# A change to a kernel

A Trainium2 kernel in raw Bass. Each change is traced through the code before it is run; then its result is given, and at the end why.

## The inputs

From the reference program:

~~~python
D_MODEL = 1024
BATCH = 1
SEQ = 512
DEPTH = 2
CHUNK = 64
Q_BLOCK = 128
N_MIXERS = 2
DIFF_HEADS = 8
DIFF_HEAD_DIM = D_MODEL // (2 * DIFF_HEADS)
SB_HEADS = 16
SB_HEAD_DIM = D_MODEL // SB_HEADS
N_GROUPS = 4
EXPERTS_PER_GROUP = 8
N_EXPERTS = N_GROUPS * EXPERTS_PER_GROUP
TOP_K = 2
EXPERT_HIDDEN = D_MODEL // 2
MOE_BLOCK = 128
RMS_EPS = 1e-6
SUBLN_EPS = 1e-5
MEM_LEN = 256
EPS = 1e-6
GLA_HEADS = 4
GLA_DV = 96
GLA_DK = 48
GLA_QK = GLA_HEADS * GLA_DK
GLA_WIDTH = GLA_HEADS * GLA_DV
GLA_GATE_RANK = 16
GLA_TAU = 16.0
GLA_CHUNK = 64
CONV_WIDTH = 256
CONV_K = 3
MLA_HEADS = 6
MLA_NOPE = 64
MLA_ROPE = 32
MLA_V = 64
MLA_Q_RANK = 256
MLA_KV_RANK = 256
MLA_WIDTH = MLA_HEADS * MLA_V
ROPE_BASE = 10000.0
D_MIX = GLA_WIDTH + CONV_WIDTH + MLA_WIDTH
MEM_HEADS = 4
MEM_HEAD_DIM = 128
MEM_INNER = MEM_HEADS * MEM_HEAD_DIM
IN_WIDTH = sum(IN_SPLITS)
_drawn_inputs = setup_inputs
def setup_inputs(seed=0):
    out = dict(first_inputs(seed))
    for name, value in second_inputs(seed + 1).items():
        if name != "x":
            out[name + "_2"] = value
    return out
def setup_inputs(seed=0):
    import zlib
    import numpy as np
    out = dict(_drawn_inputs(seed))
    spreads = {}
    factors = {'norm1_g': 3.373,
     'diff_lambda_k1': 8.0,
     'diff_lambda_q2': 8.0,
     'diff_subln_g': 3.934,
     'router_group_b': 5.185,
     'router_expert_b': 3.932,
     'gla_b_gate_2': 8.0,
     'gla_norm_2': 5.772,
     'mla_q_norm_2': 8.0,
     'mla_kv_norm_2': 8.0,
     'norm_xattn_2': 8.0,
     'norm_mem_2': 8.0,
     'norm_final_2': 2.826}
    for name, (base, spread) in spreads.items():
        noise = np.random.default_rng([zlib.crc32(name.encode()), seed]).standard_normal(out[name].shape)
        drawn = base * np.exp(spread * noise) if base else spread * noise
        out[name] = __import__('jax').numpy.asarray(drawn.astype(out[name].dtype))
    for name, factor in factors.items():
        out[name] = (out[name] * factor).astype(out[name].dtype)
    return out
~~~

## The kernel

This version passes the check below. Parts that the changes do not touch are left out, as marked.

~~~python
import math
from contextlib import ExitStack
import numpy as np
import concourse.bass as bass
from concourse import mybir
F32 = mybir.dt.float32
F32R = mybir.dt.float32r
I32 = mybir.dt.int32
ALU = mybir.AluOpType
ACT = mybir.ActivationFunctionType
AX = mybir.AxisListType.X
P = 128
D = 1024
S = 512
T = S // P
KD = D // P
DEPTH = 2
BANK = 512
BANKS = 8
SLOTS = 4
SLOT = 4096
# ... lines 22 to 26 left out
HD = 64
GROUPS = 4
PER_GROUP = 8
EXPERTS = GROUPS * PER_GROUP
HIDDEN = 512
KH = HIDDEN // P
ROWS = 64
MORE_BLOCKS = 2 * S // ROWS
MAX_BLOCKS = EXPERTS + MORE_BLOCKS
MIN_PAIRS = EXPERTS // 2
MAX_PAIRS = MAX_BLOCKS // 2
TABLE = MAX_BLOCKS + 4
MEM = 256
MT = MEM // P
GH, GDK, GDV, CHUNK = 4, 48, 96, 64
GQK, GV = GH * GDK, GH * GDV
CW = 256
MH, NOPE, ROPE, MV = 6, 64, 32, 64
MQ = NOPE + ROPE
RANK = 256
XH, XD = 4, 128
# ... lines 48 to 88 left out
    at, n = {}, 0
    for name, a in parts.items():
        at[name] = (n, a.shape[1])
# ... lines 92 to 96 left out
        self.kind, self.arg, self.fill, self.load, self.turn, self.residual = kind, arg, fill, load, turn, residual
        self.scaled, self.grouped, self.tiles_before = scaled, grouped, tiles_before
        self.updates = updates
def attention_steps(heads, ahead, per_head):
    steps = heads * T
    order = [(what, 0) for what in per_head]
# ... lines 103 to 113 left out
    order = []
# ... lines 115 to 123 left out
    at, fills = 0, {}
# ... lines 125 to 142 left out
def gla_fill(stage, what, h, part=0):
# ... lines 144 to 154 left out
AHEAD = 2
UNSCALED = ("mix", "xattn")
MOD_CHUNKS = 4
MOD_GROUPS = DEPTH * 6 * D // (MOD_CHUNKS * BANK)
MOD_EVERY = 6
MOD_FROM = 4
# ... lines 161 to 166 stand in the diff
        kinds += [("mod", layer), ("norm", ("first1", layer)), ("qkv", layer),
# ... lines 168 to 173 left out
    for layer in range(DEPTH):
# ... lines 175 to 178 left out
    kinds += [("final", 1)]
    fills = {
        "mod": 1, "norm": KD, "qkv": 24, "diff": len(diff_fills()), "stick": 0, "otrans": KD,
# ... lines 182 to 188 stand in the diff
        "qkv": [T * j + T - 1 for j in range(3 * D // BANK)],
        "project": [project_fills()["chunk", j, T - 1] for j in range(len(IN_CHUNKS))], "latent_up": [2 * T - 1, 4 * T - 1],
        "mix_out": [6, 7], "xq": [XH - 1], "x_out": [7],
    }
    plan, last_reader, fill, seen, residual, updates, scaled, grouped, tiles = [], [], 0, {}, None, 0, 0, 0, 0
    for kind, arg in kinds:
        plan.append(Stage(kind, arg, fill, len(last_reader), seen.get(kind, 0), residual,
                          scaled, grouped, tiles, updates))
# ... lines 197 to 203 stand in the diff
        if kind == "memory":
            tiles += MT
        seen[kind] = seen.get(kind, 0) + 1
        if (kind, arg) == ("mod", 1):
            continue
        for r in readers.get(kind, []):
# ... lines 210 to 216 stand in the diff
    return plan, last_reader
def build_program(nc, x, c, norm1_g, norm2_g, ada_w, ada_b, diff_w_in, diff_w_out,
# ... lines 219 to 226 left out
    plan, last_reader = plan_stages()
    ctx = ExitStack()
    with ctx:
        def sbuf(name, shape, dtype=F32):
            return ctx.enter_context(nc.sbuf_tensor(name, shape, dtype))
        def semaphore(name):
            return ctx.enter_context(nc.semaphore(name))
# ... lines 234 to 237 left out
        XN, XN_R = twofold("normed_by_token", [P, T, D])
        HT, HT_R = twofold("normed_by_feature", [P, KD, S])
        BIGA, BIGA_R = twofold("projections", [P, T * 3136])
        RING, RING_R = twofold("weight_ring", [P, SLOTS, SLOT])
        X = sbuf("residual", [P, T, D])
        GB = sbuf("gates", [P, 2, D])
        SCR, SCR_R = twofold("scratch", [P, 6144])
# ... lines 245 to 247 left out
        PS = ctx.enter_context(nc.psum_tensor("banks", [P, BANKS, BANK], F32))
# ... lines 249 to 255 left out
        ident = const("ident")
        ones = const("ones")
        SUMSQ = sbuf("sum_of_squares", [P, 32])
        RSTD = sbuf("reciprocal_rms", [P, 32])
# ... lines 260 to 270 left out
        WTS = sbuf("expert_weights", [P, 2, T])
        TABI = sbuf("slot_table", [P, 2, TABLE], I32)
        CTRL = sbuf("block_experts", [1, MAX_BLOCKS + 8], I32)
# ... lines 274 to 284 left out
        at = table_at["alibi"][0]
# ... lines 286 to 288 left out
        mod_d = nc.dram_tensor("modulation", [DEPTH, 6 * D], F32, kind="Internal").ap()
        y_d = nc.dram_tensor("y_rows", [2 * S, D], F32, kind="Internal").ap()
# ... lines 291 to 298 left out
        def full_wait(eng, n):
            eng.wait_ge(bank_full[n % BANKS], n // BANKS + 1)
        def drained_wait(eng, n):
            eng.wait_ge(bank_drained[n % BANKS], n // BANKS + 1)
        def free_wait(eng, n):
            if n >= BANKS:
                eng.wait_ge(bank_drained[n % BANKS], n // BANKS)
        def loaded_wait(eng, u):
            eng.wait_ge(slot_loaded[u % SLOTS], 16 * (u // SLOTS + 1))
        def bank(n):
            return PS[:, n % BANKS, :]
        def slot(u, width, k=KD):
            return RING[:, u % SLOTS, 0:k * width].rearrange("p (k n) -> p k n", k=k)
        def residual_wait(eng, stage, t=None):
            if stage.residual is None:
# ... lines 314 to 320 stand in the diff
                    drained_wait(eng, n + 2 * tile)
                    drained_wait(eng, n + 2 * tile + 1)
        residual_written = semaphore("residual_written")
        act_prepared = semaphore("act_prepared")
        dve_prepared = semaphore("dve_prepared")
        sumsq_ready = semaphore("sumsq_ready")
        rstd_ready = semaphore("rstd_ready")
        xn_ready = semaphore("xn_ready")
# ... lines 329 to 332 left out
        mod_columns_in = semaphore("mod_columns_in")
        mod_gates_in = semaphore("mod_gates_in")
# ... lines 335 to 363 left out
        experts_over = semaphore("experts_over")
        expert_banks_over = semaphore("expert_banks_over")
# ... lines 366 to 372 stand in the diff
        mixer_up = semaphore("mixer_up")
# ... lines 374 to 387 left out
        PARTS = 6
# ... lines 389 to 414 left out
        YB = SCR[:, 1536:2048]
        GE = SCR[:, 2048:2304]
        GR = SCR[:, 2304:2560]
        Y2 = [XN, HT.rearrange("p (t a) n -> p t (a n)", t=T)]
# ... lines 419 to 427 left out
        MEM_W = [BIGA[:, SLOT * n:SLOT * (n + 1)].rearrange("p (k n) -> p k n", k=KD) for n in range(2)]
        MEMT = BIGA[:, 8192:10240].rearrange("p (t n) -> p t n", t=MT)
        MEM_OUT = BIGA[:, 8192:10240]
        MEM_K = MEM_OUT[:, 0:XH * MEM].rearrange("p (h s) -> p h s", h=XH)
        MEM_V = MEM_OUT[:, XH * MEM:].rearrange("p (t n) -> p t n", t=MT)
        MEMHT = BIGA[:, 10240:12288].rearrange("p (k s) -> p k s", k=KD)
# ... lines 434 to 490 left out
        ROUTE = {}
        at = 0
        for name, dims in (("logits", (T, 36)), ("gmax", (T,)), ("gshift", (T, 4)), ("gexp", (T, 4)), ("gsum", (T,)),
# ... lines 494 to 498 left out
                           ("count", (32,)), ("nblocks", (32,)), ("upto", (32,)), ("first", (32,)), ("over", (T, 32)),
# ... lines 500 to 506 stand in the diff
                v = v.rearrange("p (a b) -> p a b", a=dims[0])
            if len(dims) == 3:
# ... lines 509 to 515 stand in the diff
        HALF_ROWS = [slice(HD * m, HD * m + OUTS) for m in range(2)]
        def gains(stage):
            which, layer = stage.arg
# ... lines 519 to 523 left out
        def lane_columns(stage, k):
            if stage.arg[0] == "first2":
                h, j = divmod(k, KD // 2)
                return slice(BANK * h + j, BANK * (h + 1), KD // 2)
            return slice(k, D, KD)
# ... lines 529 to 533 left out
        def group_stored(eng, g):
            eng.wait_ge(mod_stored[g % 2], 16 * (g // 2 + 1))
# ... lines 536 to 585 left out
        def unit_width(stage, i):
            return BANK
        def rounded_slot(u, width):
            return RING_R[:, (u % SLOTS) * SLOT:(u % SLOTS) * SLOT + KD * width].rearrange("p (k n) -> p k n", k=KD)
# ... lines 590 to 595 stand in the diff
        @block.sync
        def _(sp):
# ... lines 598 to 606 left out
            def load_early(stage, units):
                for i in units:
                    width, k, src = whole_loads(stage)[i]
                    u = stage.load + 2 * i
                    full_wait(sp, last_reader[u - SLOTS])
                    sp.dma_start(slot(u, width, k), src).then_inc(slot_loaded[u % SLOTS], 16)
                    loaded_early.add(u)
            for stage in plan:
                layer = stage.arg
                def modulation_columns(layer, quarters):
                    for q, part in quarters:
                        columns, row = MODC[:, q, :], mod_d[layer, part * D:(part + 1) * D]
                        if q < 2:
                            sp.dma_start(columns, row.rearrange("(p k) -> p k", p=P)).then_inc(mod_columns_in, 16)
# ... lines 621 to 634 stand in the diff
                    residual_wait(sp, stage)
                    modulation_gates(1)
                if stage.kind == "attn_out":
                    if layer:
                        drained_wait(sp, plan[[p.kind for p in plan].index("route")].fill)
                    by_lane = RW.rearrange("p (h k) n -> p h k n", h=2)
                    with nc.allow_non_contiguous_dma(reason="narrow router weights"):
                        for h in range(2):
                            rows = slice(BANK * h, BANK * (h + 1))
                            sp.dma_start(by_lane[:, h, :, 0:GROUPS], router_group_w[layer][rows].rearrange("(p k) n -> p k n", p=P)).then_inc(router_in, 16)
                            sp.dma_start(by_lane[:, h, :, GROUPS:], router_expert_w[layer][rows].rearrange("(p k) n -> p k n", p=P)).then_inc(router_in, 16)
                    sp.dma_start(RB[:, 0:GROUPS], router_group_b[layer].partition_broadcast(P)).then_inc(router_in, 16)
# ... lines 647 to 653 stand in the diff
                    if stage.arg == 1:
                        for t in range(T):
                            sp.wait_ge(residual_written, stage.updates + t + 1)
                            sp.dma_start(out[0].rearrange("(t p) n -> p t n", p=P)[:, t, :], X[:, t, :]).then_inc(stored, 16)
# ... lines 658 to 709 left out
                if stage.kind == "experts":
# ... lines 711 to 720 left out
                    for n in range(2 * PARTS):
# ... lines 722 to 724 left out
                        if n == 2 * SLOTS:
                            normed = stage_of("norm", ("first2", layer))
                            for t in range(T):
                                sp.wait_ge(xn_ready, normed.tiles_before + t + 1)
                                sp.dma_start(xn_d[t * P:(t + 1) * P, :], XN[:, t, :]).then_inc(xn_stored, 16)
                            full_wait(sp, stage_of("route", layer).fill)
                            drained_wait(sp, stage_of("route", layer).fill)
                        if n == 2 * SLOTS + 2:
                            sp.wait_ge(xn_stored, 16 * T * (layer + 1))
                        sp.dma_start(part_at(n, 4 if n % PARTS < 4 else 2), expert_parts(n // PARTS)[n % PARTS]).then_inc(s.loaded[n], 16)
                    sp.wait_ge(blocks_ready, layer + 1)
                    later_pairs = sp.value_load(CTRL[0:1, MAX_BLOCKS + 1:MAX_BLOCKS + 2], min_val=MIN_PAIRS - 1, max_val=MAX_PAIRS - 1)
                    with sp.Fori(0, later_pairs) as b:
                        for i in range(2):
                            e = sp.value_load(CTRL[0:1, bass.ds(2 * b + (i + 3), 1)], min_val=0, max_val=EXPERTS - 1)
# ... lines 740 to 746 stand in the diff
                last.then_inc(bank_full[n % BANKS], 1)
            pe.wait_ge(inputs_in, 16 * N_FIRST)
            for stage in plan:
# ... lines 750 to 762 left out
                def logit_products(route, m):
                    n = route.fill
                    if m == 0:
                        free_wait(pe, n)
                        pe.wait_ge(router_in, 96 * (route.arg + 1))
                    for k in (2 * m, 2 * m + 1):
                        drained_wait(pe, n - KD + k)
                    for k in (2 * m, 2 * m + 1):
                        last = pe.matmul(bank(n)[HALF_ROWS[k % 2], :], RW[:, k, :], HT[:, k, :], start=m == 0, stop=m == KD // 2 - 1, skip_group_check=True)
# ... lines 772 to 777 stand in the diff
                            pe.wait_ge(dve_prepared, 1)
                            mod_bias(plan[0].fill, 0)
# ... lines 780 to 783 left out
                        free_wait(pe, n)
                        for t in range(tiles):
                            if k == 0 and stage.arg[0] in UNSCALED:
                                residual_wait(pe, stage, t)
                            elif k == 0:
                                pe.wait_ge(xn_ready, stage.tiles_before + t + 1)
# ... lines 790 to 797 stand in the diff
                    return rounded_slot(u0 + 2 * i + 1, unit_width(stage, i)), rounded_slot(u0 + 2 * i, unit_width(stage, i))
# ... lines 799 to 801 left out
                def split_fill(n, out_ap, left, right):
                    free_wait(pe, n)
# ... lines 804 to 822 left out
                if stage.kind == "xq":
                    w = slot(u0, BANK)
                    loaded_wait(pe, u0)
                    for j in range(XH):
                        n = f0 + j
                        free_wait(pe, n)
                        for k in range(KD):
                            if j == 0:
                                drained_wait(pe, f0 - KD + k)
# ... lines 832 to 849 stand in the diff
                        fill_done(last, n)
                if stage.kind == "diff":
# ... lines 852 to 854 left out
                    for what, s in diff_order():
# ... lines 856 to 870 left out
                        rows = slice(i * P, (i + 1) * P)
# ... lines 872 to 957 left out
                if stage.kind == "route":
# ... lines 959 to 976 left out
                    for m in range(KD // 2):
                        n = f0 + 3 + m
                        free_wait(pe, n)
                        for k in (2 * m, 2 * m + 1):
                            for t in range(MT):
                                at = MEM * (k % 2) + t * P
# ... lines 983 to 990 left out
                if stage.kind == "experts":
# ... lines 992 to 998 left out
                    pe.wait_ge(blocks_ready, layer + 1)
# ... lines 1000 to 1006 stand in the diff
                                h = n % 2
                                w = PART_AT[PARTS * i + n].rearrange("p (k n) -> p k n", k=4)
                                pe.wait_ge(s.loaded[PARTS * i + n], 16 * b + 16)
# ... lines 1010 to 1022 left out
                            pe.wait_ge(s.y_out, 2 * b + (i + 1))
                            for h in range(2):
                                w = PART_AT[PARTS * i + 4 + h].rearrange("p (k n) -> p k n", k=2)
                                pe.wait_ge(s.loaded[PARTS * i + 4 + h], 16 * b + 16)
                                for j in range(2):
                                    for half in range(2):
# ... lines 1029 to 1034 stand in the diff
                    def rank_turns(n):
                        free_wait(pe, n)
# ... lines 1037 to 1203 left out
        def _(act):
            own = [0]
            def settle(instruction):
                own[0] += 1
                instruction.then_inc(act_done, 1)
                act.wait_ge(act_done, own[0])
            def drained(instruction, n):
                instruction.then_inc(bank_drained[n % BANKS], 1)
# ... lines 1212 to 1220 left out
            def unit_high(stage, i):
                if i == stage.units:
                    return
                u, width = stage.load + 2 * i, unit_width(stage, i)
                loaded_wait(act, u)
                if u + 1 >= SLOTS:
                    full_wait(act, last_reader[u + 1 - SLOTS])
                act.copy(rounded_slot(u + 1, width), slot(u, width)).then_inc(slot_loaded[(u + 1) % SLOTS], 16)
# ... lines 1229 to 1246 left out
            for stage in plan:
# ... lines 1248 to 1251 left out
                def squares(stage):
# ... lines 1253 to 1266 stand in the diff
                    act.wait_ge(memory_in, 48 * (layer + 1))
                    for t in range(MT):
                        last = act.activation(MEMHT[:, 4 * t:4 * t + 4, :].rearrange("p k s -> p (k s)"), MEMT[:, t, :], ACT.Square,
                                              accum_out=SUMSQ[:, MEM_AT + t:MEM_AT + t + 1])
                    last.then_inc(sumsq_ready, 1)
                if stage.kind == "final" or stage.kind == "norm" and stage.arg[0] not in UNSCALED:
                    squares(stage)
                if stage.kind == "final" and layer == 0:
# ... lines 1275 to 1281 stand in the diff
                    if stage.arg == ("first1", 0):
# ... lines 1283 to 1399 left out
                if stage.kind == "experts":
                    s = blocks[layer]
# ... lines 1402 to 1430 stand in the diff
                        for n in [made["chunk", m, t] for m in chunks for t in range(T)] + [made[what] for what in also]:
# ... lines 1432 to 1538 left out
        def _(pool):
            own = [0]
            def settle(instruction):
                own[0] += 1
                instruction.then_inc(pool_done, 1)
                pool.wait_ge(pool_done, own[0])
            def rstd(n, width, eps, ready, at=0):
                settle(pool.tensor_scalar(RSTD[:, at:at + n], SUMSQ[:, at:at + n], 1.0 / width, eps, ALU.mult, ALU.add))
                pool.tensor_tensor(RSTD[:, at:at + n], RSTD[:, at:at + n], const("minus_half")[:, 0:n], ALU.pow).then_inc(ready, 1)
            def store_group(g):
                layer, cols = mod_group(g)
                pool.dma_start(mod_d[layer, cols].rearrange("(j n) -> j n", j=MOD_CHUNKS), MOD_ROW[g % 2][0:P:32, :]).then_inc(mod_stored[g % 2], 16)
            pool.wait_ge(inputs_in, 16 * N_FIRST)
            for stage in plan:
                layer = stage.arg
# ... lines 1554 to 1560 stand in the diff
                        own[0] += 1
                        pool.wait_ge(pool_done, own[0])
                        pool.tensor_scalar(QUERY_SCALE, RSTD[:, 0:T], XD ** -0.5, None, ALU.mult).then_inc(rstd_ready, 1)
# ... lines 1564 to 1638 left out
        def _(dve):
            own = [0]
            def settle(instruction):
                own[0] += 1
                instruction.then_inc(dve_done, 1)
                dve.wait_ge(dve_done, own[0])
            def drained(instruction, n):
                instruction.then_inc(bank_drained[n % BANKS], 1)
            def unit_low_half(stage, i):
                if i == stage.units:
                    return
                u, width = stage.load + 2 * i, unit_width(stage, i)
                loaded_wait(dve, u + 1)
                dve.tensor_tensor(rounded_slot(u, width), slot(u, width), rounded_slot(u + 1, width).bitcast(F32), ALU.subtract).then_inc(unit_low, 1)
# ... lines 1653 to 1665 left out
            settle(dve.tensor_tensor(CCOL[:, 2, :], CCOL[:, 3, :], CCOL[:, 0, :], ALU.mult))
# ... lines 1667 to 1672 stand in the diff
                if stage.kind == "mod" and layer == 1:
                    dve.wait_ge(mod_columns_in, 128)
                    shift_and_gain(1, 0)
                    settle(shift_and_gain(1, 2))
                if stage.kind == "norm" and stage.arg == ("first2", 0):
                    dve.wait_ge(mod_columns_in, 64)
# ... lines 1679 to 1687 stand in the diff
                    product = product_after(stage)
# ... lines 1689 to 1695 stand in the diff
                        shift_and_gain(0, 0).then_inc(dve_prepared, 1)
                        dve.wait_ge(dve_prepared, 2)
                    for k in range(1, KD, 2):
# ... lines 1699 to 1703 left out
                        else:
                            drained(dve.tensor_scalar(dst, src_ap, gain[:, k:k + 1], shift[:, k:k + 1], ALU.mult, ALU.add), n)
# ... lines 1706 to 1712 stand in the diff
                        dve.scalar_tensor_tensor(X[:, t, :], X[:, t, :], RSTD[:, t:t + 1], GB[:, 0, :], ALU.mult, ALU.mult).then_inc(residual_written, 1)
                if stage.kind == "qkv" and layer == 0:
# ... lines 1715 to 1800 left out
                if stage.kind in ("otrans", "mtrans", "xtrans"):
                    order = turn_order(stage)
                    for i in range(1, len(order), 2):
# ... lines 1804 to 1809 left out
                        if product_after(stage):
                            chunk_low_half(product_after(stage), order[i - 1], i - 1)
                            chunk_low_half(product_after(stage), c, i)
                    if stage.kind == "otrans":
# ... lines 1814 to 1820 stand in the diff
                            cols = slice(half * BANK, (half + 1) * BANK)
                            full_wait(dve, n)
                            if stage.kind == "attn_out":
                                gated_y = SCR[:, 5120 + half * BANK:5120 + (half + 1) * BANK]
# ... lines 1825 to 1835 stand in the diff
                        return v.to_broadcast([P, T, n])
# ... lines 1837 to 1843 left out
                    drained(dve.tensor_copy(RT("by_feature")[HALF_ROWS[1], :], bank(f0)[HALF_ROWS[1], :]), f0)
# ... lines 1845 to 1928 left out
                if stage.kind == "experts":
# ... lines 1930 to 1934 left out
                    n_pairs = dve.value_load(CTRL[0:1, 0:1], min_val=MIN_PAIRS, max_val=MAX_PAIRS)
# ... lines 1936 to 1939 left out
                    with dve.Fori(0, n_pairs) as b:
                        for i in range(2):
# ... lines 1942 to 1946 left out
                            dve.tensor_tensor(GR, GR, PS[:, 1, 0:HIDDEN // 2], ALU.mult).then_inc(s.silu_steps, 1)
                            dve.wait_ge(s.silu_steps, 6 * b + (3 * i + 3))
                            dve.wait_ge(s.used, 2 * PARTS * b + (PARTS * i + 4))
                            dve.tensor_tensor(HID, GR, PS[:, 2, 0:HIDDEN // 2], ALU.mult).then_inc(s.hidden, 1)
                            dve.wait_ge(s.rows_turned, 2 * b + (i + 2))
# ... lines 1952 to 1966 stand in the diff
                    settle(last)
# ... lines 1968 to 2192 left out
~~~

## The check

Each version is built for the chip and then run in the instruction-level simulator with its race detector on. The run must end, and the outputs must be finite and agree with the reference within bounds. A version can fail by a data race, a semaphore race, a deadlock, NaN or inf, wrong values, a read of memory that it has not written, or a refusal by the build. The simulator fills memory that was never written with NaN and refuses most reads of bytes that still belong to an earlier tile.

## Change 1, to the kernel above

~~~diff
--- before.py
+++ after.py
@@ -161,6 +161,8 @@
 N_FIRST = 4
 N_MIXER = 7
 N_LATE = 2 + 4 + 9
+def by_tile(kind, arg):
+    return (kind, arg) in (("norm", ("first1", 1)), ("final", 0)) or kind == "norm" and arg[0] == "first2"
 def plan_stages():
     kinds = []
     for layer in range(DEPTH):
@@ -182,7 +184,7 @@
         "attn_out": 8, "memory": 0, "route": 4 + KD // 2, "experts": 0, "combine": 0, "final": 0,
         "project": len(project_fills()), "latent_up": 4 * T, "latent": MH * (2 + 3 * T),
         "gla": GH * 6, "conv": 2, "mtrans": KD, "mix_out": 8,
-        "xq": XH, "xkv": XH + MT, "xattn": 3 * XH * T, "xtrans": XH, "x_out": 8,
+        "xq": XH, "xkv": MT, "xattn": 3 * XH * T, "xtrans": XH, "x_out": 8,
     }
     readers = {
         "diff": [diff_fills()["mod", g] for g in range(1, MOD_GROUPS) for _ in range(MOD_CHUNKS)], "attn_out": [6, 7],
@@ -197,7 +199,7 @@
         plan[-1].units = UNITS.get((kind, arg), 0)
         plan[-1].units_before = sum(stage.units for stage in plan[:-1])
         plan[-1].splits_before = KD * sum(stage.units > 0 for stage in plan[:-1])
-        scaled += kind in ("norm", "memory", "final")
+        scaled += T if by_tile(kind, arg) else kind in ("norm", "memory", "final")
         grouped += (kind in ("otrans", "latent_up")) + GH * (kind == "gla")
         if kind == "norm" and arg[0] not in UNSCALED:
             tiles += T
@@ -210,7 +212,9 @@
             last_reader += [fill + r] * (2 if (kind, arg) in UNITS else 1)
         if kind in ("attn_out", "mix_out", "x_out"):
             residual = ("fills", fill)
-        if kind in ("combine", "final"):
+        if (kind, arg) == ("final", 0):
+            residual = ("finals", T)
+        elif kind in ("combine", "final"):
             updates += T
             residual = ("updates", updates)
         fill += fills[kind]
@@ -314,7 +318,9 @@
                 return
             how, n = stage.residual
             tiles = range(T) if t is None else [t]
-            if how == "updates":
+            if how == "finals":
+                eng.wait_ge(final_written, tiles[-1] + 1)
+            elif how == "updates":
                 eng.wait_ge(residual_written, n - T + 1 + tiles[-1])
             else:
                 for tile in tiles:
@@ -366,7 +372,8 @@
         memory_in = semaphore("memory_in")
         memory_stored = semaphore("memory_stored")
         rows_back = [semaphore(f"rows_back{t}") for t in range(T)]
-        weighted = semaphore("weighted")
+        final_written = semaphore("final_written")
+        memory_keys_full = semaphore("memory_keys_full")
         gain_in = semaphore("gain_in")
         mixer_in = semaphore("mixer_in")
         tail_split = semaphore("tail_split")
@@ -500,7 +507,7 @@
                            ("place", (T, 32)), ("blockof", (T, 32)), ("picked", (T, 32)), ("places_of", (2, T)),
                            ("blocks_of", (2, T)), ("places", (2 * T, P)), ("blocks", (2 * T, TABLE)), ("empty", (TABLE,)),
                            ("target", (TABLE,)), ("source", (TABLE,)), ("past", (MORE_BLOCKS, 32)), ("expert", (MORE_BLOCKS,)),
-                           ("pairs", (1,)), ("by_feature", (S,))):
+                           ("pairs", (1,))):
             size = math.prod(dims)
             v = SCR[:, at:at + size]
             if len(dims) == 2:
@@ -509,7 +516,8 @@
                 v = v.rearrange("p (a b c) -> p a b c", a=dims[0], b=dims[1])
             ROUTE[name] = v
             at += size
-        assert at <= 6144
+        assert at <= 4096
+        ROUTE["by_feature"] = SCR[:, 4096:4096 + S]
         def RT(name):
             return ROUTE[name]
         OUTS = GROUPS + EXPERTS
@@ -590,6 +598,13 @@
         def product_after(stage, steps=1):
             after = [p for p in plan[plan.index(stage):] if p.kind != "memory"][steps]
             return after if after.units else None
+        KEYS_AFTER = MIN_PAIRS // 4
+        KEY_BANKS = PS[:, 5:7, :].rearrange("p b n -> p (b n)")
+        G2 = GB[:, 1, 0:BANK]
+        def next_product(stage):
+            return next(p for p in plan[plan.index(stage):] if p.units)
+        def next_normed(stage):
+            return next(p for p in plan[plan.index(stage):] if by_tile(p.kind, p.arg))
         def stage_of(kind, layer):
             return next(stage for stage in plan if (stage.kind, stage.arg) == (kind, layer))
         block = ctx.enter_context(nc.Block())
@@ -621,14 +636,16 @@
                         else:
                             sp.dma_start(columns.rearrange("p (h k) -> p h k", h=2), row.rearrange("(h p k) -> p h k", h=2, p=P)).then_inc(mod_columns_in, 16)
                 def modulation_gates(layer):
-                    for which, part in enumerate((2, 5)):
-                        sp.dma_start(GB[:, which, :], mod_d[layer, part * D:(part + 1) * D].partition_broadcast(P)).then_inc(mod_gates_in, 16)
+                    sp.dma_start(GB[:, 0, :], mod_d[layer, 2 * D:3 * D].partition_broadcast(P)).then_inc(mod_gates_in, 16)
+                    for h in range(2):
+                        rows = slice(ROWS * h, ROWS * (h + 1))
+                        sp.dma_start(G2[rows, :], mod_d[layer, 5 * D + BANK * h:5 * D + BANK * (h + 1)].partition_broadcast(ROWS)).then_inc(mod_gates_in, 16)
                 if stage.kind == "mod" and layer == 0:
                     bias_row(0)
                     for i in range(MOD_CHUNKS):
                         sp.dma_start(FIRST_ADA[i], ada_rows(0, i)).then_inc(first_ada_in[i], 16)
                 if stage.kind == "mod" and layer == 1:
-                    load_early(stage_of("qkv", 1), range(2))
+                    load_early(stage_of("qkv", 1), [1])
                     for g in range(3, MOD_GROUPS):
                         group_stored(sp, g)
                     modulation_columns(1, ((0, 0), (1, 1), (2, 3), (3, 4)))
@@ -647,7 +664,7 @@
                     sp.dma_start(RB[:, GROUPS:], router_expert_b[layer].rearrange("g e -> (g e)").partition_broadcast(P)).then_inc(router_in, 16)
                 if stage.kind == "final" and stage.arg == 0:
                     sp.dma_start(GB[:, 0, :], final_norm_g.partition_broadcast(P)).then_inc(gain_in, 16)
-                    load_early(stage_of("project", 0), range(2))
+                    load_early(stage_of("project", 0), [1])
                 if stage.kind == "final" and stage.arg == 1:
                     residual_wait(sp, stage)
                     sp.dma_start(GB[:, 0, :], norm_final_2.partition_broadcast(P)).then_inc(gain_in, 16)
@@ -740,7 +757,14 @@
                             for n, src in enumerate(expert_parts(e)):
                                 sp.wait_ge(s.used, 2 * PARTS * b + (PARTS * i + n + 1))
                                 sp.dma_start(part_at(PARTS * i + n, 4 if n < 4 else 2), src).then_inc(s.loaded[PARTS * i + n], 16)
+                    product = next_product(stage)
+                    sp.wait_ge(s.used, 2 * PARTS * later_pairs + (product.load % SLOTS + 1) * 2)
+                    load_early(product, [0])
                     sp.wait_ge(expert_banks_over, 2 * (layer + 1))
+                    sp.wait_ge(experts_over, layer + 1)
+                    for t in range(T):
+                        for j in range(2):
+                            sp.dma_start(Y2[j][:, t, :], y_d[j * S + t * P:j * S + (t + 1) * P, :]).then_inc(rows_back[t], 16)
         @block.tensor
         def _(pe):
             def fill_done(last, n):
@@ -772,6 +796,24 @@
                     return last
                 if stage.kind == "norm":
                     _, tiles, _, _ = gains(stage)
+                    if by_tile(stage.kind, stage.arg) or stage.arg == ("mix", 0):
+                        rows = X if stage.arg[0] in UNSCALED else XN
+                        early = range(KD - 2)
+                        order = [(t, k) for chunks in (early, range(KD - 2, KD)) for t in range(T - 1) for k in chunks]
+                        for t, k in order + [(T - 1, k) for k in range(KD)]:
+                            n = f0 + k
+                            if k == 0 and stage.arg[0] in UNSCALED:
+                                residual_wait(pe, stage, t)
+                            elif k == 0:
+                                pe.wait_ge(xn_ready, stage.tiles_before + t + 1)
+                            if t == 0:
+                                free_wait(pe, n)
+                            last = pe.transpose(bank(n)[:, t * P:(t + 1) * P], rows[:, t, lane_columns(stage, k)], ident)
+                            if t == T - 1:
+                                fill_done(last, n)
+                                if stage.arg[0] == "first2" and k % 2 and k > 1:
+                                    logit_products(stage_of("route", stage.arg[1]), k // 2 - 1)
+                        continue
                     for k in range(KD):
                         n = f0 + k
                         if stage.arg == ("first1", 0) and k == KD - 1:
@@ -790,8 +832,6 @@
                             rows = X if stage.arg[0] in UNSCALED else XN
                             last = pe.transpose(bank(n)[:, t * P:(t + 1) * P], rows[:, t, lane_columns(stage, k)], ident)
                         fill_done(last, n)
-                        if stage.arg[0] == "first2" and k % 2 and k > 1:
-                            logit_products(stage_of("route", stage.arg[1]), k // 2 - 1)
                 def unit_ready(i):
                     loaded_wait(pe, u0 + 2 * i + 1)
                     pe.wait_ge(unit_low, stage.units_before + i + 1)
@@ -832,18 +872,8 @@
                             last = pe.matmul(bank(n), w[:, k, j * P:(j + 1) * P], HT[:, k, :], start=k == 0, stop=k == KD - 1)
                         fill_done(last, n)
                 if stage.kind == "xkv":
-                    turned_at = f0 - 1 - KD // 2
-                    pe.wait_ge(memory_in, 48 * (layer + 1))
-                    for j in range(XH):
-                        n = f0 + j
-                        free_wait(pe, n)
-                        for k in range(KD):
-                            if j == 0 and k % 2 == 0:
-                                drained_wait(pe, turned_at + k // 2)
-                            last = pe.matmul(bank(n)[:, 0:MEM], MEM_W[0][:, k, j * P:(j + 1) * P], MEMHT[:, k, :], start=k == 0, stop=k == KD - 1)
-                        fill_done(last, n)
                     for t in range(MT):
-                        n = f0 + XH + t
+                        n = f0 + t
                         free_wait(pe, n)
                         for k in range(KD):
                             last = pe.matmul(bank(n), MEMHT[:, k, t * P:(t + 1) * P], MEM_W[1][:, k, :], start=k == 0, stop=k == KD - 1)
@@ -1000,7 +1030,7 @@
                     n_pairs = pe.value_load(CTRL[0:1, 0:1], min_val=MIN_PAIRS, max_val=MAX_PAIRS)
                     pe.wait_ge(s.gathered, 16)
                     rows_by_feature()
-                    with pe.Fori(0, n_pairs) as b:
+                    def pair(b):
                         for i in range(2):
                             pe.wait_ge(s.rows_ready, 2 * b + (i + 1))
                             for n in range(4):
@@ -1029,6 +1059,19 @@
                                         last = pe.matmul(PS[ROWS * half:ROWS * (half + 1), 4, :], HIDT[:, j, h, :], w[:, j, BANK * half:BANK * (half + 1)],
                                                          start=h == 0 and j == 0, stop=h == 1 and j == 1, skip_group_check=True)
                                 last.then_inc(s.used, 1)
+                    def memory_keys():
+                        for m in range(KD // 2):
+                            drained_wait(pe, f0 - 1 - KD // 2 + m)
+                        pe.wait_ge(memory_in, 48 * (layer + 1))
+                        for j in range(XH):
+                            for k in range(KD):
+                                last = pe.matmul(KEY_BANKS[:, MEM * j:MEM * (j + 1)], MEM_W[0][:, k, j * P:(j + 1) * P], MEMHT[:, k, :], start=k == 0, stop=k == KD - 1)
+                        last.then_inc(memory_keys_full, 1)
+                    with pe.Fori(0, KEYS_AFTER) as b:
+                        pair(b)
+                    memory_keys()
+                    with pe.Fori(KEYS_AFTER, n_pairs) as b:
+                        pair(b)
                     pe.wait_ge(expert_banks_over, 2 * (layer + 1))
                 if stage.kind == "project":
                     made = {what: f0 + n for what, n in project_fills().items()}
@@ -1253,14 +1296,17 @@
                     for t in range(T):
                         residual_wait(act, stage, t)
                         last = act.activation(XN[:, t, :], X[:, t, :], ACT.Square, accum_out=SUMSQ[:, t:t + 1])
-                    last.then_inc(sumsq_ready, 1)
+                        if by_tile(stage.kind, stage.arg):
+                            last.then_inc(sumsq_ready, 1)
+                    if not by_tile(stage.kind, stage.arg):
+                        last.then_inc(sumsq_ready, 1)
                 def memory_out():
                     before = [p for p in plan[:plan.index(stage)] if p.kind == "xkv"][-1]
                     for t in range(MT):
-                        n = before.fill + XH + t
+                        n = before.fill + t
                         full_wait(act, n)
                         drained(act.copy(MEM_V[:, t, :], bank(n)), n)
-                    for n in range(before.fill, before.fill + XH + MT):
+                    for n in range(before.fill, before.fill + MT):
                         drained_wait(act, n)
                     act.dma_start(memory_d[before.arg], MEM_OUT).then_inc(memory_stored, 16)
                 if stage.kind == "memory":
@@ -1275,7 +1321,7 @@
                     memory_out()
                 if stage.kind == "norm":
                     _, tiles, gain, shift = gains(stage)
-                    if product_after(stage):
+                    if product_after(stage) and stage.arg not in (("first1", 1), ("mix", 0)):
                         unit_high(product_after(stage), 0)
                     if stage.arg == ("first1", 1):
                         memory_out()
@@ -1402,29 +1448,22 @@
                     act.wait_ge(blocks_ready, layer + 1)
                     n_pairs = act.value_load(CTRL[0:1, 0:1], min_val=MIN_PAIRS, max_val=MAX_PAIRS)
                     act.sem_inc(s.y_out, 1)
-                    with act.Fori(0, n_pairs) as b:
+                    def pair(b):
                         for i in range(2):
                             act.wait_ge(s.used, 2 * PARTS * b + (PARTS * i + 2))
                             act.activation(GE, PS[:, 1, 0:HIDDEN // 2], ACT.Exp, scale=-1.0).then_inc(s.gate_exp, 1)
                             act.wait_ge(s.hidden_turned, 2 * b + (i + 1))
                             act.copy(HIDT.rearrange("p j h s -> p (j h s)"), PS[:, 3, 0:2 * P]).then_inc(s.hidden_ready, 1)
-                            act.wait_ge(s.used, 2 * PARTS * b + (PARTS * i + 6))
-                            act.wait_ge(s.y_free, 2 * b + (i + 1))
-                            act.copy(YB, PS[:, 4, :]).then_inc(s.y_out, 1)
+                    with act.Fori(0, KEYS_AFTER) as b:
+                        pair(b)
+                    act.wait_ge(memory_keys_full, layer + 1)
+                    act.copy(MEM_OUT[:, 0:XH * MEM], KEY_BANKS)
+                    with act.Fori(KEYS_AFTER, n_pairs) as b:
+                        pair(b)
                     act.drain().then_inc(expert_banks_over, 1)
                 if stage.kind == "combine":
                     act.wait_ge(expert_banks_over, 2 * (layer + 1))
-                    act.wait_ge(experts_over, layer + 1)
-                    for t in range(T):
-                        for j in range(2):
-                            act.dma_start(Y2[j][:, t, :], y_d[j * S + t * P:j * S + (t + 1) * P, :]).then_inc(rows_back[t], 16)
-                    for t in range(T):
-                        act.wait_ge(rows_back[t], 32 * (layer + 1))
-                        act.mul(Y2[0][:, t, :], Y2[0][:, t, :], WTS[:, 0, t:t + 1]).then_inc(weighted, 1)
-                    before = plan[plan.index(stage) - 1]
-                    for j in range(XH):
-                        full_wait(act, before.fill + j)
-                        drained(act.copy(MEM_K[:, j, :], bank(before.fill + j)[:, 0:MEM]), before.fill + j)
+                    unit_high(next_product(stage), 0)
                 if stage.kind == "project":
                     made = {what: f0 + n for what, n in project_fills().items()}
                     def silu(at, width, chunks, also=()):
@@ -1554,7 +1593,11 @@
                 if stage.kind == "memory":
                     pool.wait_ge(sumsq_ready, stage.scaled + 1)
                     rstd(MT, D, 1e-6, rstd_ready, MEM_AT)
-                if stage.kind in ("norm", "final"):
+                if by_tile(stage.kind, stage.arg):
+                    for t in range(T):
+                        pool.wait_ge(sumsq_ready, stage.scaled + t + 1)
+                        rstd(1, D, 1e-6, rstd_ready, t)
+                elif stage.kind in ("norm", "final"):
                     pool.wait_ge(sumsq_ready, stage.scaled + 1)
                     if stage.kind == "norm" and stage.arg[0] == "xattn":
                         rstd(T, D, 1e-6, pool_done)
@@ -1667,6 +1710,13 @@
             dve.tensor_copy(CB, CCOL[:, 2, :].unsqueeze(2).to_broadcast([P, KD, 32])).then_inc(dve_prepared, 1)
             for stage in plan:
                 f0, layer = stage.fill, stage.arg
+                def tile_normed(normed, t):
+                    dve.wait_ge(rstd_ready, normed.scaled + t + 1)
+                    if normed.kind == "final":
+                        dve.wait_ge(gain_in, 16)
+                        dve.scalar_tensor_tensor(X[:, t, :], X[:, t, :], RSTD[:, t:t + 1], GB[:, 0, :], ALU.mult, ALU.mult).then_inc(final_written, 1)
+                    else:
+                        dve.tensor_scalar(XN[:, t, :], X[:, t, :], RSTD[:, t:t + 1], None, ALU.mult).then_inc(xn_ready, 1)
                 def shift_and_gain(layer, q):
                     dve.tensor_copy(COLS[:, q, :], MODC[:, q, :])
                     return dve.scalar_tensor_tensor(COLS[:, q + 1, :], MODC[:, q + 1, :], 1.0, GCOL[:, q + layer, :], ALU.add, ALU.mult)
@@ -1679,9 +1729,7 @@
                     settle(shift_and_gain(0, 2))
                 if stage.kind == "norm":
                     src, tiles, gain, shift = gains(stage)
-                    if stage.arg[0] == "first2":
-                        dve.memset(RT("by_feature")[32:64, :], 0.0)
-                    if stage.arg[0] not in UNSCALED:
+                    if stage.arg[0] not in UNSCALED and not by_tile(stage.kind, stage.arg):
                         dve.wait_ge(rstd_ready, stage.scaled + 1)
                         for t in range(tiles):
                             dve.tensor_scalar(XN[:, t, :], src[:, t, :], RSTD[:, t:t + 1], None, ALU.mult).then_inc(xn_ready, 1)
@@ -1689,7 +1737,7 @@
                     if stage.arg == ("first1", 0):
                         full_wait(dve, plan[0].fill)
                         drained(dve.tensor_copy(MOD_ROW[0], bank(plan[0].fill)), plan[0].fill)
-                    if product:
+                    if product and stage.arg not in (("first1", 1), ("mix", 0)):
                         unit_low_half(product, 0)
                     if stage.arg == ("first1", 0):
                         dve.wait_ge(mod_columns_in, 32)
@@ -1706,7 +1754,7 @@
                         if product:
                             chunk_low_half(product, k - 1)
                             chunk_low_half(product, k)
-                if stage.kind == "final":
+                if stage.kind == "final" and stage.arg:
                     dve.wait_ge(rstd_ready, stage.scaled + 1)
                     dve.wait_ge(gain_in, 16 * (stage.turn + 1))
                     for t in range(T):
@@ -1814,7 +1862,7 @@
                         unit_low_half(product_after(stage), 1)
                 if stage.kind in ("attn_out", "mix_out", "x_out"):
                     if stage.kind == "attn_out":
-                        dve.wait_ge(mod_gates_in, 32 * (layer + 1))
+                        dve.wait_ge(mod_gates_in, 48 * (layer + 1))
                     for t in range(T):
                         for half in range(2):
                             n = f0 + 2 * t + half
@@ -1825,11 +1873,16 @@
                                 settle(dve.tensor_tensor(gated_y, bank(n), GB[:, 0, cols], ALU.mult))
                                 drained(dve.tensor_tensor(X[:, t, cols], X[:, t, cols], gated_y, ALU.add), n)
                                 if (t, half) == (1, 1):
+                                    dve.memset(RT("by_feature")[32:64, :], 0.0)
                                     dve.wait_ge(rstd_ready, stage.scaled)
                                     for m in range(MT):
                                         dve.tensor_scalar(MEMT[:, m, :], MEMT[:, m, :], RSTD[:, MEM_AT + m:MEM_AT + m + 1], None, ALU.mult).then_inc(xn_ready, 1)
                             else:
                                 drained(dve.tensor_tensor(X[:, t, cols], X[:, t, cols], bank(n), ALU.add), n)
+                        if stage.kind == "attn_out" and t:
+                            tile_normed(next_normed(stage), t - 1)
+                    if stage.kind == "attn_out":
+                        tile_normed(next_normed(stage), T - 1)
                 if stage.kind == "route":
                     def over(name, n, inner=None):
                         v = RT(name).unsqueeze(2)
@@ -1952,15 +2005,19 @@
                             dve.tensor_tensor(XGT, turned, gains_at, ALU.mult).then_inc(s.rows_scaled, 1)
                             dve.wait_ge(s.rows_scaled, 2 * b + (i + 2))
                             dve.tensor_tensor(XGT, XGT, shifts_at, ALU.add).then_inc(s.rows_ready, 1)
+                            dve.wait_ge(s.used, 2 * PARTS * b + (PARTS * i + 6))
+                            dve.wait_ge(s.y_free, 2 * b + (i + 1))
+                            dve.tensor_tensor(YB, PS[:, 4, :], G2, ALU.mult).then_inc(s.y_out, 1)
                     dve.drain().then_inc(expert_banks_over, 1)
                 if stage.kind == "combine":
+                    unit_low_half(next_product(stage), 0)
                     for t in range(T):
                         dve.wait_ge(rows_back[t], 32 * (layer + 1))
-                        dve.wait_ge(weighted, T * layer + t + 1)
-                        y1, y2 = Y2[0][:, t, :], Y2[1][:, t, :]
-                        settle(dve.scalar_tensor_tensor(y1, y2, WTS[:, 1, t:t + 1], y1, ALU.mult, ALU.add))
-                        settle(dve.tensor_tensor(y1, y1, GB[:, 1, :], ALU.mult))
-                        dve.tensor_tensor(X[:, t, :], X[:, t, :], y1, ALU.add).then_inc(residual_written, 1)
+                        settle(dve.scalar_tensor_tensor(X[:, t, :], Y2[0][:, t, :], WTS[:, 0, t:t + 1], X[:, t, :], ALU.mult, ALU.add))
+                        dve.scalar_tensor_tensor(X[:, t, :], Y2[1][:, t, :], WTS[:, 1, t:t + 1], X[:, t, :], ALU.mult, ALU.add).then_inc(residual_written, 1)
+                        if t:
+                            tile_normed(next_normed(stage), t - 1)
+                    tile_normed(next_normed(stage), T - 1)
                 def rotate(dst1, dst2, x1, x2, cos, sin, tmp):
                     for out_ap, a, table in ((tmp[0], x1, cos), (tmp[1], x2, sin), (tmp[2], x2, cos), (tmp[3], x1, sin)):
                         last = dve.tensor_tensor(out_ap, a, table, ALU.mult)
~~~

### Trace

1. Hunks in order.
- `by_tile` names norm first1/1, final/0 and every first2. `xkv` fills go from XH+MT=6 to 2. `scaled` grows by 4 for by-tile stages. The residual after final 0 becomes `("finals", T)`.
- New semaphores are `final_written` and `memory_keys_full`; `weighted` goes.
- Route scratch must end by 4096, with `by_feature` at SCR 4096:4608. `KEY_BANKS` is PSUM banks 5 and 6. `G2` is GB[:,1,0:512].
- SP: gates take three DMAs, unit 0 of the next product loads at the end of experts, and rows_back DMAs move to SP.
- PE: transposes run tile-major for by-tile norms and mix/0. Memory keys are made after pair 3.
- ACT: sumsq is signalled per tile, the Y copy goes, the key copy arrives, and `unit_high` moves to combine.
- Pool: rstd per tile. DVE: `tile_normed` inside attn_out and combine, memset moved, gated Y copy, new combine arithmetic.

2. Residual counters. Combines 0 and 1 raise `updates` to 4 and 8; final 0 raises nothing and signals `final_written` four times. Final 1 has `stage.updates`=8, so SP waits 9..12, and DVE's four later increments meet that. Mix waits `final_written` 1..4. Final 0's own residual is ("updates", 8), so ACT waits 5..8. The counts agree.

3. Per-tile rstd. ACT signals once per tile in `squares`, Pool waits `stage.scaled + t + 1`, and DVE waits `normed.scaled + t + 1`. Each semaphore has one producing engine in the printed lines. Pool writes only column t of RSTD and settles between its two operations. Does DVE read X before its own write lands? `tile_normed` waits on rstd, which follows ACT's read of X, which follows DVE's completion increment, so the Vector read-after-write is closed by semaphores.

4. Does attn_out deadlock? At the end of t=1 DVE waits for tile 0's rstd. ACT needs only fills 0 and 1 drained, which DVE did at t=0. The memory rows take their `xn_ready` at (1,1), before `tile_normed(…, 0)`, so `tiles_before` order holds. `mod_gates_in` 48 matches three DMAs per layer.

5. PE transposes. Order is t=0..2 over k=0..5, then t=0..2 over k=6,7, then t=3 over all k. At first2, k=5 reuses the bank of attn_out fill 5, drained by DVE at t=2. That needs only fills PE issued earlier. Every (t,k) occurs once, and `free_wait` comes at t=0 for each k. Reads at k=6,7 follow the earlier k=0 waits on PE. The banks are distinct, and transposes overwrite disjoint columns with no accumulation to lose. Logits m=0,1,2 come at k=3,5,7 of t=3; m=0 waits for drained fills k=0,1, whose last transposes are already issued. No cycle.

6. At first1/1, `free_wait` may stop on an xkv bank, drained in `memory_out` after ACT's squares. Squares wait for `residual_written`, from combine on DVE. DVE needs rows_back, the unit halves and rstd, and none of these needs a PE norm transpose. It resolves.

7. Expert Y path. PE block j waits `y_out` j+1. ACT's initial increment gives 1 and DVE gives the rest. DVE's first increment follows used 6, which PE reaches only after waiting for ACT's increment, so neither can stand in for the other. DVE issues the next `rows_ready` before waiting used 6, and PE needs no later DVE result for that part. Can ACT overwrite HIDT early, having lost its wait on used 6? The next block's cumulative used+2 wait covers the preceding six increments. GE's next write also follows PE's wait on `rows_ready`, after DVE's use of GE.

8. G2 layout. PS bank 4 holds output columns 0:512 on partitions 0:64 and 512:1024 on 64:128. G2 loads the same halves on the same partitions. `tensor_tensor(YB, PS[:, 4, :], G2)` has one PSUM input and SBUF output, legal on Vector. The gate before weighting is algebraically equal, with both weights then added to X.

9. Memory keys. j=0,1 fill bank 5 in 256-column pieces; j=2,3 fill bank 6. Does a later start destroy an earlier key? The Trainium skill's PSUM page says the start clears bits, not data, and each earlier group is finished. Each product stays in one bank. `f0 - 1 - 4 + m` is route fill 3+m, the four memory transposes. `memory_in` was waited by ACT in memory and is waited by PE again. KEYS_AFTER is 16//4=4, below the minimum 16 pairs, so both loop pieces run.

10. Are banks 5 and 6 busy with experts? Printed expert accesses name banks 1 to 4. The row-turn bank lies in lines left out, as does any wait for route drains before the first pair; the xkv reduction shifts layer 1's bank numbering by four. Those lines cannot be judged. The memory drains themselves are waited before the keys.

11. ACT copies banks 5:7 after `memory_keys_full`. MEM_OUT[0:1024] overlays MEMT, whose PE reads precede the drained fills PE waited on. Does the later `memory_d` DMA see it? `act.drain().then_inc(expert_banks_over, 1)` follows the copy and ACT waits for 2*(layer+1) before `memory_out`. V now uses fills 0 and 1 in PE and ACT alike.

12. Early unit. With later_pairs = n_pairs-1, slot s awaits 12*(n_pairs-1)+2s+2: the last readers of parts 2s and 2s+1. For s=3 that is part 7, count 8. `part_at` is left out, but the split at `n == 2 * SLOTS` fits two parts per slot. ACT writes slot u+1 only after `expert_banks_over`; DVE then waits loaded u+1. Norm first1/1 and mix/0 skip both halves, so each unit is made once. SP loads unit 1 afterwards.

13. Rows back. Y2 is XN and HT, also holding late parts. DVE waits the last used before its drain, so SP's `expert_banks_over` wait covers PE's reads; `experts_over` covers y_d. ACT's Square overwrites XN tile t only after DVE's residual increment, past the settled Y2[0] read. HT is rewritten only after all four tiles. For final 0, SP issues the gain without waiting on combine, so DVE's `gain_in` wait ends.

14. `by_feature` memset now runs at attn_out (1,1), SCR 4096:4608; gated_y begins at 5120. The full fill means PE is past attention work. Printed route entries sum to 184+128+128+384+16+1024+416+156+512+17=2965, leaving 1131 for five lines left out. The assertion cannot be formed fully; the buffer's end at 4608 also stays below 5120.

15. Weighing: no certain fault appears. The riskiest new access is ACT's copy of banks 5 and 6 over MEM_OUT, closed by `act.wait_ge(memory_keys_full, layer + 1)` and later by the drain. Remaining doubt is the unseen expert bank use, layer 1's shifted banks, and the scratch sum. The forecast is a pass.

Verdict before the run: it passes the check (chance of passing: 77 in 100).

### Result

The version failed with a data race.

~~~text
RaceCondition: Single-core race (core 0)
READ(columns) without proper synchronization with prior op WRITE(columns) which is DVE instruction #323, but this READ is only synchronized with DVE instructions through #322.
Prior Instruction I-11576 : DVE TensorCopy wait:S[mod_columns_in]>=64 out=[dt.float32@columns_set+16:[[32, 128], [1, 8]]] in=[dt.float32@modulation_columns_set+16:[[32, 128], [1, 8]]] 
Current Instruction I-8747 : ACT Activation wait:S[bank_full6]>=23 out=[dt.float32@normed_by_feature_set:[[4096, 128], [1, 512]]] in=[dt.float32@banks_set+3072:[[4096, 128], [1, 512]], dt.float32@columns_set+16:[[32, 128], [1, 1]], dt.float32@columns_set+24:[[32, 128], [1, 1]], 0] func=ActivationFunctionType.Identity  update:S[bank_drained6]++1
~~~

## Trying a fix

The prior instruction is DVE's copy into COLS column 16, quarter 2, waiting mod_columns_in>=64: `shift_and_gain(0, 2)` in norm first2/0. The current one is ACT's activation, waiting bank_full6>=23 and reading columns 16 and 24. ACT learns of COLS only through PE's transposes, which wait xn_ready. The change moved those increments into attn_out through `tile_normed`, ahead of the copy, so they vouch only through DVE #322. The same slip stands at first1/1: combine 0 issues its xn_ready before DVE's mod 1 block writes quarters 0 to 3. COLS must be settled before the fourth xn_ready, since each bank_full follows tile T - 1. Writing just before the last `tile_normed` keeps the tile-wise order and needs no new semaphore.

~~~diff
--- before.py
+++ after.py
@@ -1721,11 +1721,4 @@
                     dve.tensor_copy(COLS[:, q, :], MODC[:, q, :])
                     return dve.scalar_tensor_tensor(COLS[:, q + 1, :], MODC[:, q + 1, :], 1.0, GCOL[:, q + layer, :], ALU.add, ALU.mult)
-                if stage.kind == "mod" and layer == 1:
-                    dve.wait_ge(mod_columns_in, 128)
-                    shift_and_gain(1, 0)
-                    settle(shift_and_gain(1, 2))
-                if stage.kind == "norm" and stage.arg == ("first2", 0):
-                    dve.wait_ge(mod_columns_in, 64)
-                    settle(shift_and_gain(0, 2))
                 if stage.kind == "norm":
                     src, tiles, gain, shift = gains(stage)
@@ -1883,4 +1876,7 @@
                             tile_normed(next_normed(stage), t - 1)
                     if stage.kind == "attn_out":
+                        if layer == 0:
+                            dve.wait_ge(mod_columns_in, 64)
+                            settle(shift_and_gain(0, 2))
                         tile_normed(next_normed(stage), T - 1)
                 if stage.kind == "route":
@@ -2018,4 +2014,8 @@
                         if t:
                             tile_normed(next_normed(stage), t - 1)
+                    if layer == 0:
+                        dve.wait_ge(mod_columns_in, 128)
+                        shift_and_gain(1, 0)
+                        settle(shift_and_gain(1, 2))
                     tile_normed(next_normed(stage), T - 1)
                 def rotate(dst1, dst2, x1, x2, cos, sin, tmp):
~~~

The fourth xn_ready now follows settled COLS writes, so PE's bank_full carries them to ACT at both norms. The new risk is a wait cycle. For 128, SP issues the columns before its residual wait in mod 1; for 64, the issuing line is left out but likely stands before the memory or norm work. No semaphore count changes. Faults hidden behind this one, such as the banks of the memory keys, weigh more. Chance of passing: 66 in 100.

The patched version passed the check.

The pass bears out the cause of the reported race at first2/0 and shows that neither wait closes a cycle; the patched version was not run on a chip. The second race, at first1/1, is read from the code alone, because the failing run stopped at the first. The patch cures the fault. Its two placements were tested only together. That the loads for count 64 come early enough was a guess at left-out lines, which the run bears out. A semaphore that DVE increments after it has settled the columns, and that ACT waits for before it reads COLS, would also order the two; a wait on `mod_columns_in` alone would not, since it covers only the loads into MODC.

## Why change 1 failed

The rule is that engines run independently and only semaphores order them, as the Trainium skill's overview states; unsynchronised access to the same memory is a real hazard. An increment covers only what its engine did, or had learned by its waits, before it. Before the change DVE settled the columns first and incremented `xn_ready` afterwards, so ACT's wait on the filled bank inherited that order through PE.

Nothing on a chip would keep ACT from reading an old or unwritten shift and gain, which would give wrong values; this version was not run on one.

The trace in hindsight. Step 3 followed `dve.tensor_scalar(XN[:, t, :], ... ).then_inc(xn_ready, 1)` only for RSTD and X. It assumed that moving the increment mattered only to the data it names. Step 5 then let PE go on `xn_ready` without asking what ACT and DVE read when they drain those banks.

`_, tiles, gain, shift = gains(stage)` in ACT's norm was the line to hold against `settle(shift_and_gain(0, 2))`, which stayed in DVE's norm stage. The same comparison exposes `shift_and_gain(1, 0)` in `mod` 1. No step visited either block.

Step 15's "no certain fault appears" is therefore wrong. The recounted numbers stand: 2965 words and 1131 left, and count 8 for slot 3.

To carry over. When a semaphore increment moves to an earlier stage, list every read and write on that engine between the new and old positions. For each, check whether another engine relied on the increment, directly or through a third engine, to order its own conflicting access to the same bytes, and whether any other wait still orders it.
